# A change to a kernel

A Trainium2 kernel in raw Bass. Each change is traced through the code before it is run; then its result is given, and at the end why.

## The inputs

From the reference program:

~~~python
D_MODEL = 1024
BATCH = 1
SEQ = 256
DEPTH = 2
CHUNK = 64
POOL_WIDTH = D_MODEL // 4
POOL_WINDOWS = (2, 4, 8, 16)
POOL_GROUPS = len(POOL_WINDOWS)
POOL_GROUP_DIM = POOL_WIDTH // POOL_GROUPS
CONV_WIDTH = D_MODEL // 4
CONV_KERNEL = 31
ATTN_HEADS = 8
HEAD_DIM = 64
ATTN_WIDTH = ATTN_HEADS * HEAD_DIM
N_BRANCH = 3
Q_BLOCK = 128
D_FF = 2816
N_EXPERTS = 8
TOP_K = 2
D_FF_EXPERT = 3584
EPS = 1e-6
N_DENSE = (DEPTH + 1) // 2
N_MOE = DEPTH // 2
OFF_POOL = 0
OFF_CONV = OFF_POOL + POOL_WIDTH
OFF_Q = OFF_CONV + 2 * CONV_WIDTH
OFF_K = OFF_Q + ATTN_WIDTH
OFF_V = OFF_K + ATTN_WIDTH
OFF_F = OFF_V + ATTN_WIDTH
OFF_G = OFF_F + ATTN_HEADS
IN_COLS = OFF_G + N_BRANCH * D_MODEL
kernel_name = "hybrid_pool_conv_fox_moe_trunk"
_drawn_inputs = setup_inputs
def setup_inputs(seed: int = 0) -> dict:
    key = jax.random.key(seed)
    ks = jax.random.split(key, 32)
    L, D = DEPTH, D_MODEL
    nrm = lambda k, shape, fan_in: jax.random.normal(k, shape, jnp.float32) * (fan_in ** -0.5)
    gain = lambda k, shape: 1.0 + 0.05 * jax.random.normal(k, shape, jnp.float32)
    small = lambda k, shape: 0.02 * jax.random.normal(k, shape, jnp.float32)
    return {
        "x": jax.random.normal(ks[0], (BATCH, SEQ, D), jnp.float32),
        "g_mix": gain(ks[1], (L, D)),
        "w_in": nrm(ks[2], (L, D, IN_COLS), D),
        "b_gate": small(ks[3], (L, N_BRANCH * D)),
        "b_forget": jax.random.uniform(ks[4], (L, ATTN_HEADS), jnp.float32, 1.0, 6.0),
        "pool_w": nrm(ks[5], (L, POOL_GROUPS, POOL_GROUP_DIM, POOL_GROUP_DIM), POOL_GROUP_DIM),
        "pool_scale": gain(ks[6], (L, POOL_WIDTH)),
        "conv_w": nrm(ks[7], (L, CONV_KERNEL, CONV_WIDTH), CONV_KERNEL),
        "conv_b": small(ks[8], (L, CONV_WIDTH)),
        "conv_ln_g": gain(ks[9], (L, CONV_WIDTH)),
        "conv_ln_b": small(ks[10], (L, CONV_WIDTH)),
        "q_norm_g": gain(ks[11], (L, HEAD_DIM)),
        "k_norm_g": gain(ks[12], (L, HEAD_DIM)),
        "w_br_pool": nrm(ks[13], (L, POOL_WIDTH, D), POOL_WIDTH),
        "w_br_conv": nrm(ks[14], (L, CONV_WIDTH, D), CONV_WIDTH),
        "w_br_attn": nrm(ks[15], (L, ATTN_WIDTH, D), ATTN_WIDTH),
        "w_out": nrm(ks[16], (L, D, D), D),
        "g_ffn": gain(ks[17], (L, D)),
        "ffn_w1": nrm(ks[18], (N_DENSE, D, D_FF), D),
        "ffn_w3": nrm(ks[19], (N_DENSE, D, D_FF), D),
        "ffn_w2": nrm(ks[20], (N_DENSE, D_FF, D), D_FF),
        "router_w": nrm(ks[21], (N_MOE, D, N_EXPERTS), D),
        "exp_w1": nrm(ks[22], (N_MOE, N_EXPERTS, D, D_FF_EXPERT), D),
        "exp_w3": nrm(ks[23], (N_MOE, N_EXPERTS, D, D_FF_EXPERT), D),
        "exp_w2": nrm(ks[24], (N_MOE, N_EXPERTS, D_FF_EXPERT, D), D_FF_EXPERT),
    }
def setup_inputs(seed=0):
    import zlib
    import numpy as np
    out = dict(_drawn_inputs(seed))
    spreads = {}
    factors = {'b_gate': 2.678, 'conv_ln_b': 2.748, 'k_norm_g': 3.007}
    for name, (base, spread) in spreads.items():
        noise = np.random.default_rng([zlib.crc32(name.encode()), seed]).standard_normal(out[name].shape)
        drawn = base * np.exp(spread * noise) if base else spread * noise
        out[name] = __import__('jax').numpy.asarray(drawn.astype(out[name].dtype))
    for name, factor in factors.items():
        out[name] = (out[name] * factor).astype(out[name].dtype)
    return out
~~~

## The kernel

This version passes the check below. Parts that the changes do not touch are left out, as marked.

~~~python
from contextlib import ExitStack
import numpy as np
import concourse.bass as bass
from concourse import mybir
F32 = mybir.dt.float32
F32R = mybir.dt.float32r
I32 = mybir.dt.int32
U32 = mybir.dt.uint32
ALU = mybir.AluOpType
ACT = mybir.ActivationFunctionType
AX_X = mybir.AxisListType.X
P = 128
D = 1024
KC = D // P
S = 256
TT = S // P
DEPTH = 2
HEADS = 8
HD = 64
# ... lines 20 to 30 left out
RING = 6
PIECE = 2048
C_IDENT, C_HALVES, C_UPTO, C_ONES, C_AFTER, C_BEFORE, C_MASK, C_IOTA, C_POOL = range(9)
N_CONST = C_POOL + 3 * len(WINDOWS)
A_GMIX, A_GFFN, A_BGATE, A_PSCALE, A_CONVW, A_CONVB, A_LNG, A_LNB, A_QG, A_KG, A_BF = (
    0, 8, 16, 40, 42, 104, 106, 108, 110, 111, 112)
A_EPS, A_EPS64, A_POOLW, A_WF, A_ROUTER = 120, 121, 122, 378, 442
N_PARAM = A_ROUTER + 56 + P
SMALL = 2 * KC * 8 - 8 + P
P_CONV, P_Q, P_K, P_V, P_POOL, P_GATE, P_BRPOOL, P_BRCONV, P_BRATTN, P_OUT = 0, 2, 4, 6, 8, 9, 21, 22, 23, 25
MIX_PIECES = 29
DENSE_BLOCKS = D_FF // S
# ... lines 43 to 48 stand in the diff
UNITS = 37
ACT_UNITS = [1, 6, 7, 8] + list(range(9, 21))
DVE_UNITS = [0, 2, 3, 4, 5] + list(range(21, 37))
UNIT_PIECE = list(range(21)) + [21] * 4 + [22] * 4 + [23] * 2 + [24] * 2 + list(range(25, 29))
UNIT_BANK = [0, 1, 2, 4, 5, 0, 1, 2, 5] + [u % 3 for u in range(9, UNITS)]
# ... lines 54 to 60 stand in the diff
LOW_ORDER = {0: 1, 4: 2, 5: 3, 6: 4, 2: 5, 7: 6}
def pieces_of_mixer(l, w_in, w_br_pool, w_br_conv, w_br_attn, w_out):
    win = w_in[l].rearrange("(k p) n -> p k n", p=P)
    wout = w_out[l].rearrange("(k p) n -> p k n", p=P)
    attn = w_br_attn[l].rearrange("(k p) n -> p k n", p=P)
    columns = [OFF_CONV, OFF_CONV + 256, OFF_Q, OFF_Q + 256, OFF_K, OFF_K + 256, OFF_V, OFF_V + 256, OFF_POOL]
    columns += [OFF_G + 256 * i for i in range(12)]
    out = [(win[:, :, c:c + 256], KC) for c in columns]
    out += [(w_br_pool[l].rearrange("(k p) n -> p k n", p=P), 2), (w_br_conv[l].rearrange("(k p) n -> p k n", p=P), 2)]
    out += [(attn[:, :, 512 * i:512 * i + 512], 4) for i in range(2)]
    out += [(wout[:, :, 256 * i:256 * i + 256], KC) for i in range(4)]
    assert len(out) == MIX_PIECES
    return out
def trunk(nc, xt, consts, params, w_in, w_br_pool, w_br_conv, w_br_attn, w_out,
          ffn_w1, ffn_w3, ffn_w2, exp_w1, exp_w3, exp_w2, out):
    with ExitStack() as ctx:
        def sb(name, shape, dt=F32):
            return ctx.enter_context(nc.sbuf_tensor(name, shape, dt))
        def sem(name):
            return ctx.enter_context(nc.semaphore(name))
        bank = [ctx.enter_context(nc.psum_tensor(f"bank{i}", [P, 512], F32)) for i in range(8)]
# ... lines 82 to 86 left out
        hf = sb("h_full", [P, KC, S])
# ... lines 88 to 98 left out
        with ExitStack() as mix:
            def mb(name, shape, dt=F32):
                return mix.enter_context(nc.sbuf_tensor(name, shape, dt))
# ... lines 102 to 112 left out
            vt = mb("vt", [P, TT, 512])
# ... lines 114 to 116 left out
            nlf = mb("neg_log_forget", [P, TT, 64])
            sel8 = mb("head_rows", [P, 8], F32R)
            prob = mb("prob", [P, 2, 384])
            probT = mb("probT", [P, 384])
        yf = cs
        attn = rt[:, S:2 * S], rinv[:, S:2 * S]
        qk = hf
# ... lines 124 to 144 stand in the diff
        permC = sb("perm_copy", [P, TT, P])
        permT = sb("perm_t", [P, S], F32R)
        perm = sb("perm", [P, TT, P], F32R)
        lg = sb("lg", [P, TT, 8])
        top = sb("top", [P, TT, 8])
        topi = sb("topi", [P, TT, 8], U32)
        topf = sb("topf", [P, TT, 8])
        wt = sb("wt", [P, 4, TT])
        pick = sb("pick", [P, 2, TT, 8])
        tmp8 = sb("tmp8", [P, TT, 8])
        cnt = sb("cnt", [P, 6, 8])
        over = sb("over", [P, EXTRA_JOBS, 8])
        jobs = sb("jobs", [P, 3, TT, 12])
        jobf = sb("jobf", [P, 16])
        jobi = sb("jobi", [P, 16], I32)
        gcol = sb("gate_column", [P, TT])
        gslot = sb("gate_of_slot", [P, 1])
# ... lines 162 to 174 left out
        raw_in = [sem(f"raw_in{i}") for i in range(RING)]
# ... lines 176 to 179 left out
        ident = C(C_IDENT)
# ... lines 181 to 184 left out
        def unit_ready(eng, l, u):
            if UNIT_LAST[u]:
                eng.wait_ge(s["used"], BASE[l] + UNIT_PIECE[u] + 1)
            else:
                eng.wait_ge(s["unit_part"], PARTS * l + UNIT_LAST[:u + 1].count(False))
# ... lines 190 to 196 left out
        def load_piece(sp, c, r, src, k):
            if not (isinstance(r, int) and c < RING):
                sp.wait_ge(s["used"], num(c - RING + 1, r))
            sp.dma_start(fold(raw[c % RING][:], k), src).then_inc(raw_in[c % RING], 16)
        def split_high(act, c, r=0):
            act.wait_ge(raw_in[c % RING], 16 * (c // RING + 1) if isinstance(r, int) else r * 16 + 16 * (c // RING + 1))
            nc.scalar.activation(wh[c % RING][:], raw[c % RING][:], ACT.Copy).then_inc(s["high_done"], 1)
        def split_low(dve, c, r=0):
            dve.wait_ge(s["high_done"], num(c + 1, r))
            nc.vector.tensor_tensor(wl[c % RING][:], raw[c % RING][:], wh[c % RING][:].bitcast(F32),
                                    ALU.subtract).then_inc(s["split_done"], 1)
        def take_piece(pe, c, r=0, k=KC):
            pe.wait_ge(s["split_done"], num(c + 1, r))
            return fold(wh[c % RING][:], k), fold(wl[c % RING][:], k)
        def products(pe, dst, terms, start=True, stop=True):
            for i, (lh, ll, rh, rl) in enumerate(terms):
                pe.matmul(dst, lh, rh, start=start and i == 0, stop=False)
                pe.matmul(dst, lh, rl, start=False, stop=False)
                last = pe.matmul(dst, ll, rh, start=False, stop=stop and i == len(terms) - 1)
            return last
        block = ctx.enter_context(nc.Block())
        @block.sync
        def _(sp):
            for m in range(4):
                sp.dma_start(xT[:, 2 * m:2 * m + 2, :], xt[:, 2 * m:2 * m + 2, :]).then_inc(x_in[m], 16)
            sp.dma_start(par[:], params).then_inc(s["par_in"], 16)
# ... lines 223 to 225 left out
            for l in range(DEPTH):
                for n, (src, k) in enumerate(pieces_of_mixer(l, w_in, w_br_pool, w_br_conv, w_br_attn, w_out)):
                    load_piece(sp, BASE[l] + n, 0, src, k)
                    if l == 0 and n == 1:
                        sp.dma_start(cst[:], consts).then_inc(s["const_in"], 16)
                if l == 0:
                    load_piece(sp, DENSE0, 0, d1[:, :, 0:S], KC)
                    load_piece(sp, DENSE0 + 1, 0, d3[:, :, 0:S], KC)
                    with sp.Fori(0, (DENSE_BLOCKS - 1) // 2) as i:
                        for u in range(2):
                            c = DENSE0 + 2 + 3 * u
                            at = bass.ds(i * (2 * S) + (u + 1) * S, S)
                            load_piece(sp, c, i, d1[:, :, at], KC)
                            load_piece(sp, c + 1, i, d3[:, :, at], KC)
                            load_piece(sp, c + 2, i, d2[bass.ds(i * 2 + u, 1)].rearrange("b p k n -> (b p) k n"), 2)
                    load_piece(sp, DENSE0 + DENSE_PIECES - 1, 0, d2[DENSE_BLOCKS - 1], 2)
            e1 = exp_w1[0].rearrange("e (k p) n -> e p k n", p=P)
            e3 = exp_w3[0].rearrange("e (k p) n -> e p k n", p=P)
# ... lines 244 to 262 stand in the diff
            with sp.Fori(1, njobs) as j:
                job(j, sp.value_load(jobi[0:1, bass.ds(j, 1)], min_val=0, max_val=EXPERTS - 1))
            for q in range(4):
                sp.wait_ge(s["m_add"], njobs * 4 + (q + 1))
                t, c = q // 2, 512 * (q % 2)
                sp.dma_start(out[0, t * P:t * P + P, c:c + 512], xacc[:, t, c:c + 512]).then_inc(s["stored"], 16)
            sp.wait_ge(s["stored"], 64)
        @block.gpsimd
        def _(pool):
            for l in range(DEPTH):
# ... lines 273 to 276 left out
                for m in range(4):
                    pool.wait_ge(s["unit_used_dve"], len(DVE_UNITS) * l + DVE_UNITS.index(25 + m) + 1)
                    dst = hf[:, 2 * m:2 * m + 2, :]
                    nc.gpsimd.tensor_tensor(dst, dst, gate[:, 8 + 2 * m:8 + 2 * m + 2, :],
                                            ALU.add).then_inc(s["two_merged"], 1)
        @block.scalar
        def _(act):
# ... lines 284 to 289 left out
            def norm(nn, ahead=()):
# ... lines 291 to 295 left out
                for g in range(4):
                    act.wait_ge(s["norm_h"], 8 * nn + 2 * g + 2)
                    nc.scalar.activation(hH[:, 2 * g:2 * g + 2, :], hf[:, 2 * g:2 * g + 2, :],
                                         ACT.Copy).then_inc(s["h_high_done"], 1)
                for c in ahead[1:]:
                    split_high(act, c)
            def mixer(l):
# ... lines 303 to 322 left out
                for n in range(3, MIX_PIECES):
                    if 16 <= n <= 23:
# ... lines 325 to 328 left out
                        nc.scalar.activation(probT[:], bank[6][:, 0:384], ACT.Copy).then_inc(s["prob_t_out"], 1)
# ... lines 330 to 336 left out
                    if n == 5:
                        nc.scalar.activation(identr[:], ident, ACT.Copy).then_inc(s["consts_r"], 1)
                        nc.scalar.activation(maskr[:], C(C_MASK), ACT.Copy).then_inc(s["consts_r"], 1)
                    if n == 13:
                        act.wait_ge(s["pooled_ready"], l + 1)
                        nc.scalar.activation(pooled, fold(bank[3][:], 2), ACT.Copy).then_inc(s["pool_in_ready"], 1)
                    if n == 15:
                        act.wait_ge(s["y_full"], 2 * l + 1)
                        nc.scalar.activation(yH[:, 0:2, :], yf[:], ACT.Copy).then_inc(s["y_high_done"], 1)
                    if n >= 18 and n <= 24 and n % 2 == 0:
                        c = (n - 18) // 2
                        act.wait_ge(s["values_copied"], 4 * l + c + 1)
                        nc.scalar.activation(yH[:, 4 + c, :], attn[c % 2], ACT.Copy).then_inc(s["y_high_done"], 1)
# ... lines 350 to 356 left out
                    if n == 23:
# ... lines 358 to 360 left out
                        nc.scalar.activation(yH[:, 2:4, :], yf[:], ACT.Copy).then_inc(s["y_high_done"], 1)
# ... lines 362 to 379 left out
                    if 9 <= n <= 11:
                        u = n - 3
                        unit_ready(act, l, u)
                        dst = pt_ if u == P_POOL else vt[:, :, 256 * (u - P_V):256 * (u - P_V) + 256]
                        nc.scalar.activation(dst, fold(bank[UNIT_BANK[u]][:], 2), ACT.Copy).then_inc(s["unit_used_act"], 1)
                    if n == 11:
                        act.wait_ge(s["bias_sum"], l + 1)
                        nc.scalar.activation(crow[0:64, :], bank[6][0:64, 0:384], ACT.Copy).then_inc(s["bias_high"], 1)
                    if 12 <= n <= 23:
                        gate_out(n - 3)
                    if n >= 17 and n <= 23 and n % 2 == 1:
# ... lines 391 to 394 left out
                        nc.scalar.activation(attn[c % 2], bank[7][:, 0:S], ACT.Copy).then_inc(s["values_copied"], 1)
# ... lines 396 to 406 left out
            def dense():
                norm(1)
                def block_steps(par_, before, last=False):
                    act.wait_ge(s["used"], before * 3 + (DENSE0 + 2) - last)
                    nc.scalar.activation(sl[:], bank[par_][:], ACT.Silu).then_inc(s["d_silu"], 1)
                    act.wait_ge(s["d_mult"], before + 1)
                    nc.scalar.activation(gH2 if last else gH[:], gu[:], ACT.Copy).then_inc(s["d_high"], 1)
# ... lines 414 to 426 left out
            def experts():
                norm(3)
                split_high(act, MOE0)
                split_high(act, MOE0 + 1)
                for f in range(8):
                    act.wait_ge(s["fill"], f + 1)
                    dst = (htH if f < 4 else htL)[:, f % 4 // 2, 512 * (f % 2):512 * (f % 2) + 512]
                    nc.scalar.activation(dst, bank[f % 7][:], ACT.Copy).then_inc(s["fill_act"], 1)
                for f in range(8, 12):
                    act.wait_ge(s["fill"], f + 1)
                    dst = xacc[:, f % 4 // 2, 512 * (f % 2):512 * (f % 2) + 512]
                    nc.scalar.activation(dst, bank[f % 7][:], ACT.Copy).then_inc(s["fill_act"], 1)
                split_high(act, MOE0 + 2)
                act.wait_ge(s["r_lg"], 1)
                nc.scalar.activation(wt[:, 1, :], wt[:, 0, :], ACT.Exp).then_inc(s["r_exp"], 1)
                def gather_out(g, count):
                    act.wait_ge(s["m_gather"], count + g + 1)
                    dst = (hgH if g < 2 else hgL)[:, 4 * (g % 2):4 * (g % 2) + 4, :]
                    nc.scalar.activation(dst, fold(bank[GATHER_BANKS[g]][:], 4), ACT.Copy).then_inc(s["m_gout"], 1)
                def y_out(j):
                    act.wait_ge(s["used"], j * JOB_PIECES + MOE0)
                    act.wait_ge(s["m_ptout"], j * 2 + 2)
# ... lines 449 to 460 stand in the diff
                    r0, c = j * EXP_BLOCKS, MOE0
                    if not isinstance(j, int):
                        for k in range(3):
# ... lines 464 to 488 stand in the diff
                with act.Fori(1, njobs) as j:
                    job(j)
                y_out(njobs)
            act.wait_ge(s["ones_set"], 1)
            for m in range(4):
                squares(0, m)
            act.wait_ge(s["par_in"], 16)
            for l in range(DEPTH):
                nc.scalar.activation(half[:], A(l, A_BGATE, 24), ACT.Copy, scale=0.5).then_inc(s["wf_high"], 1)
                nc.scalar.activation(wfH[:], A(l, A_WF, SMALL), ACT.Copy).then_inc(s["wf_high"], 1)
# ... lines 499 to 501 left out
        def _(dve):
# ... lines 503 to 508 left out
            def norm(nn):
# ... lines 510 to 512 left out
                def low(g):
                    dve.wait_ge(s["h_high_done"], 4 * nn + g + 1)
                    nc.vector.tensor_tensor(hL[:, 2 * g:2 * g + 2, :], hf[:, 2 * g:2 * g + 2, :],
                                            hH[:, 2 * g:2 * g + 2, :].bitcast(F32),
                                            ALU.subtract).then_inc(s["h_low_done"], 1)
                for k in range(KC):
                    nc.vector.scalar_tensor_tensor(
                        out=hf[:, k, :], in0=xT[:, k, :], scalar=A(nn // 2, (A_GMIX, A_GFFN)[nn % 2] + k),
                        in1=rinv[:, 0:S], op0=ALU.mult, op1=ALU.mult).then_inc(s["norm_h"], 1)
# ... lines 522 to 524 left out
            def mixer(l):
# ... lines 526 to 542 left out
                nc.vector.scalar_tensor_tensor(out=fg[:, 1, :], in0=fg[:, 0, :], scalar=-1.0, in1=fg[:, 0, :],
                                               op0=ALU.mult, op1=ALU.max).then_inc(s["f_soft"], 1)
# ... lines 545 to 566 left out
                def head_norm(h):
# ... lines 568 to 570 left out
                    for t, (a, z) in enumerate(((0, 128), (128, 384))):
                        nc.vector.tensor_scalar(prob[:, h % 2, a:z], prob[:, h % 2, a:z], pinv[:, h % 2, t:t + 1],
                                                None, ALU.mult).then_inc(s["prob_done"], 1)
                def branch(u):
                    br, m = divmod(u - 21, 4)
                    unit_ready(dve, l, u)
                    dst = hf[:, 2 * m:2 * m + 2, :]
# ... lines 578 to 582 left out
                    if br == 2:
                        dve.wait_ge(s["unit_used_dve"], len(DVE_UNITS) * l + DVE_UNITS.index(u) + 1)
                        dve.wait_ge(s["two_merged"], 4 * l + m + 1)
                        nc.vector.tensor_tensor(dst, dst, g, ALU.add).then_inc(s["merged"], 1)
                def residual(u):
                    m = u - 33
                    unit_ready(dve, l, u)
                    if m == 0:
                        step(nc.vector.tensor_tensor(xT[:, 1, :], xT[:, 1, :], bank[4][:, S:2 * S], ALU.add))
                        stepped()
                        nc.vector.tensor_tensor(xT[:, 0, :], xT[:, 0, :], bank[UNIT_BANK[u]][:, 0:S],
                                                ALU.add).then_inc(s["unit_used_dve"], 1)
                        return
                    nc.vector.tensor_tensor(xT[:, 2 * m:2 * m + 2, :], xT[:, 2 * m:2 * m + 2, :],
                                            fold(bank[UNIT_BANK[u]][:], 2), ALU.add).then_inc(s["unit_used_dve"], 1)
                def merged_low(m):
                    dve.wait_ge(s["merged_high"], 4 * l + m + 1)
                    nc.vector.scalar_tensor_tensor(
                        out=hL[:, 2 * m:2 * m + 2, :], in0=hf[:, 2 * m:2 * m + 2, :], scalar=0.5,
                        in1=hH[:, 2 * m:2 * m + 2, :].bitcast(F32), op0=ALU.mult,
                        op1=ALU.subtract).then_inc(s["merged_low"], 1)
                def y_low_attn(c):
                    dve.wait_ge(s["y_high_done"], 6 * l + HIGH_ORDER[4 + c])
                    nc.vector.tensor_tensor(yL[:, 4 + c, :], attn[c % 2], yH[:, 4 + c, :].bitcast(F32),
                                            ALU.subtract).then_inc(s["y_low_done"], 1)
                for n in range(3, MIX_PIECES):
# ... lines 609 to 683 left out
                    if n == 7:
                        dve.wait_ge(s["act_step"], 2 * l + 2)
                        dve.wait_ge(s["nlf_zero"], l + 1)
                        for at in (0, 32):
                            nc.vector.tensor_tensor(nlf[:, :, at:at + 8], fg[:, 3, :].rearrange("p (t h) -> p t h", t=TT),
                                                    fg[:, 4, :].rearrange("p (t h) -> p t h", t=TT),
                                                    ALU.subtract).then_inc(s["nlf_in"], 1)
                        nc.vector.tensor_tensor(sel8[:], ident[:, 0:8], ident[:, 32:40],
                                                ALU.add).then_inc(s["head_rows"], 1)
                    if n == 11:
                        dve.wait_ge(s["bias_high"], l + 1)
                        nc.vector.tensor_tensor(crow[32:64, :], bank[6][32:64, 0:384], crow[32:64, :].bitcast(F32),
                                                ALU.subtract).then_inc(s["bias_low"], 1)
# ... lines 697 to 706 left out
            def dense():
                norm(1)
                nc.vector.memset(zero[:].bitcast(F32), 0.0).then_inc(s["zeros"], 1)
                def block_steps(par_, before, last=False):
# ... lines 711 to 713 left out
                    nc.vector.tensor_tensor(gu[:], sl[:], bank[2 + par_][:], ALU.mult).then_inc(s["d_mult"], 1)
                    dve.wait_ge(s["d_high"], before + 1)
                    nc.vector.tensor_tensor(gL2 if last else gL[:], gu[:], (gH2 if last else gH[:]).bitcast(F32),
                                            ALU.subtract).then_inc(s["d_low"], 1)
# ... lines 718 to 728 left out
                for m in range(4):
# ... lines 730 to 733 left out
                    nc.vector.tensor_tensor(xT[:, 2 * m:2 * m + 2, :], xT[:, 2 * m:2 * m + 2, :], fold(bank[4 + m][:], 2),
                                            ALU.add).then_inc(s["d_res"], 1)
                dve.wait_ge(s["d_res"], 4)
            def route():
# ... lines 738 to 751 left out
                nc.vector.tensor_tensor(wt[:, 0, :], top[:, :, 1], top[:, :, 0], ALU.subtract).then_inc(s["r_lg"], 1)
# ... lines 753 to 760 left out
                nc.vector.tensor_tensor(sel, pick[:, 0], pick[:, 1], ALU.add).then_inc(s["r_pick"], 1)
                split_low(dve, MOE0 + 1)
                dve.wait_ge(s["r_rank"], 1)
                nc.vector.tensor_copy(jobs[:, 1, :, 0:8], bank[7][:, 32:48].rearrange("p (t e) -> p t e", t=TT)).then_inc(s["tables"], 1)
# ... lines 765 to 767 left out
            def job_table():
# ... lines 769 to 795 left out
                for k in range(EXTRA_JOBS):
                    for q in range(3):
                        step(nc.vector.tensor_tensor(tmp8[:], jobs[:, q, :, 0:8],
                                                     over[:, k, :].unsqueeze(1).to_broadcast([P, TT, 8]), ALU.mult))
                        stepped()
                        step(nc.vector.tensor_reduce(jobs[:, q, :, 8 + k:9 + k], tmp8[:], AX_X, ALU.add))
                        stepped()
                step(nc.vector.tensor_scalar(jobs[:, 1, :, 8:8 + EXTRA_JOBS], jobs[:, 1, :, 8:8 + EXTRA_JOBS], -float(P), None, ALU.add))
                step(nc.vector.tensor_copy(jobf[:, 0:8], iota8))
                step(nc.vector.tensor_scalar(jobf[:, 8:8 + EXTRA_JOBS], cnt[:, 3, 0:EXTRA_JOBS], -1.0, 16.0, ALU.mult, ALU.add))
                step(nc.vector.tensor_scalar(jobf[:, 12:13], cnt[:, 5, 0:1], float(EXPERTS), None, ALU.add))
                stepped()
                step(nc.vector.tensor_scalar(jobf[:, 8:8 + EXTRA_JOBS], jobf[:, 8:8 + EXTRA_JOBS], float(EXPERTS - 1), None, ALU.min))
                stepped()
                nc.vector.tensor_copy(jobi[:], jobf[:]).then_inc(s["jobs_ready"], 1)
            def make_perm(q, dst, j):
                for t in range(TT):
                    nc.vector.tensor_scalar(dst[:, t, :], C(C_IOTA), jobs[:, 1, t, bass.ds(j, 1)], jobs[:, q, t, bass.ds(j, 1)],
                                            ALU.is_equal, ALU.mult).then_inc(s["m_perm"], 1)
# ... lines 815 to 821 stand in the diff
                nc.vector.memset(ysH[:].bitcast(F32), 0.0).then_inc(s["m_yhigh"], 2)
                nc.vector.memset(ysL[:].bitcast(F32), 0.0).then_inc(s["m_ylow"], 2)
                route()
                split_low(dve, MOE0 + 2)
# ... lines 826 to 838 stand in the diff
                        nc.vector.scalar_tensor_tensor(
                            out=ysL[:, 512 * h:512 * h + 512], in0=bank[2 + h][:], scalar=gslot[:],
                            in1=ysH[:, 512 * h:512 * h + 512].bitcast(F32), op0=ALU.mult,
                            op1=ALU.subtract).then_inc(s["m_ylow"], 1)
                def job(j):
                    r0, c = j * EXP_BLOCKS, MOE0
                    for k in range(3 if isinstance(j, int) else 0, 4):
# ... lines 846 to 881 stand in the diff
                with dve.Fori(1, njobs) as j:
                    job(j)
                y_low(njobs)
                for q in range(4):
                    add_rows(njobs * 4, q)
            nc.vector.memset(warm[:], 1.0).then_inc(s["ones_set"], 1)
# ... lines 888 to 891 left out
            for l in range(DEPTH):
                dve.wait_ge(s["wf_high"], 2 * l + 2)
                nc.vector.tensor_tensor(wfL[:], A(l, A_WF, SMALL), wfH[:].bitcast(F32), ALU.subtract).then_inc(s["wf_low"], 1)
# ... lines 895 to 897 left out
        def _(pe):
# ... lines 899 to 912 left out
            def small_turn(b, at, count, name):
                pe.wait_ge(s["f_copied"], count)
# ... lines 915 to 922 left out
            def channel_unit(l, u, H, L, act_h, act_l, columns, between=None):
                bank_free(l, u)
                K = H.shape[1]
# ... lines 926 to 934 left out
            def mixer(l):
# ... lines 936 to 1003 left out
                for n in range(P_BRPOOL):
                    H, L = take_piece(pe, b + n)
# ... lines 1006 to 1040 left out
                for n in range(P_BRPOOL, P_OUT):
                    first, K, units = {P_BRPOOL: (0, 2, 4), P_BRCONV: (2, 2, 4), P_BRATTN: (4, 4, 2), P_BRATTN + 1: (4, 4, 2)}[n]
                    need = {P_BRPOOL: LOW_ORDER[0], P_BRCONV: LOW_ORDER[2], P_BRATTN: 6, P_BRATTN + 1: 6}[n]
                    pe.wait_ge(s["y_low_done"], 6 * l + need)
                    H, L = take_piece(pe, b + n, 0, K)
# ... lines 1046 to 1048 left out
                for n in range(P_OUT, MIX_PIECES):
# ... lines 1050 to 1052 left out
                    H, L = take_piece(pe, b + n)
# ... lines 1054 to 1072 left out
            def dense():
                def up(c, r, b, first=False):
                    H, L = take_piece(pe, c, r)
                    for m in range(2):
                        for k in range(KC):
                            if first and m == 0 and k % 2 == 0:
                                pe.wait_ge(s["h_low_done"], 4 + k // 2 + 1)
                            ins = products(pe, bank[b][:, m * S:m * S + S], [
                                (H[:, k, m * P:m * P + P], L[:, k, m * P:m * P + P], hH[:, k, :], hL[:, k, :])],
                                start=k == 0, stop=k == KC - 1)
                    ins.then_inc(s["used"], 1)
                def down(c, r, count, stop=False):
                    gh, gl = (gH2, gL2) if stop else (gH, gL)
                    H, L = take_piece(pe, c, r, 2)
                    pe.wait_ge(s["d_low"], count)
                    for m in range(KC):
                        ins = products(pe, bank[4 + m // 2][:, (m % 2) * S:(m % 2) * S + S], [
                            (H[:, k, m * P:m * P + P], L[:, k, m * P:m * P + P],
                             gh[:, k * S:k * S + S], gl[:, k * S:k * S + S]) for k in range(2)],
                            start=False, stop=stop and m % 2 == 1)
                        if stop and m in (1, 3, 5):
                            ins.then_inc(s["d_y"], 1)
                    ins.then_inc(s["used"], 1)
# ... lines 1096 to 1109 left out
            def experts():
                small_h(bank[7][:, S:2 * S], 64, 3)
                for f in range(12):
                    src = (hH, hL, xT)[f // 4]
                    if f >= 7:
                        pe.wait_ge(s["fill_act"], f - 6)
                    if f == 4:
                        small_turn(7, 0, 3, "r_logits")
                    t, half_ = f % 4 // 2, f % 2
                    for k in range(4):
                        a = src[:, 4 * half_ + k, t * P:t * P + P]
                        ins = pe.transpose(bank[f % 7][:, k * P:k * P + P], a if f >= 8 else a.bitcast(F32), ident)
                    ins.then_inc(s["fill"], 1)
                pe.wait_ge(s["r_pick"], 1)
                sel = [jobs[:, 0, t, 0:8] for t in range(TT)]
# ... lines 1125 to 1127 left out
                pe.matmul(bank[7][:, 64:72], C(C_ONES), sel[0], start=True, stop=False)
                pe.matmul(bank[7][:, 64:72], C(C_ONES), sel[1], start=False, stop=True).then_inc(s["r_rank"], 1)
                def gather(g):
                    src = htH if g < 2 else htL
                    for k in range(4):
                        ch = 4 * (g % 2) + k
                        for t in range(TT):
# ... lines 1135 to 1164 stand in the diff
                        ins.then_inc(s["m_comb"], 1)
                pe.wait_ge(s["fill_act"], 8)
                pe.wait_ge(s["m_perm"], 2)
                for g in range(4):
                    gather(g)
                pe.wait_ge(s["fill_act"], 12)
# ... lines 1171 to 1208 stand in the diff
                with pe.Fori(1, njobs) as j:
                    job(j)
                pe.wait_ge(s["m_yhigh"], njobs * 2 + 2)
                pe.wait_ge(s["m_ylow"], njobs * 2 + 2)
                pe.wait_ge(s["m_ptout"], njobs * 2 + 2)
                combine(njobs * 4)
# ... lines 1215 to 1233 left out
def layer_params(i, l):
# ... lines 1235 to 1251 left out
    for g in range(4):
        lo, at = HD * (g % 2), A_POOLW + P * (g // 2) + HD * (g % 2)
# ... lines 1254 to 1275 left out
~~~

## The check

Each version is built for the chip and then run in the instruction-level simulator with its race detector on. The run must end, and the outputs must be finite and agree with the reference within bounds. A version can fail by a data race, a semaphore race, a deadlock, NaN or inf, wrong values, a read of memory that it has not written, or a refusal by the build. The simulator fills memory that was never written with NaN and refuses most reads of bytes that still belong to an earlier tile.

## Change 1, to the kernel above

~~~diff
--- before.py
+++ after.py
@@ -43,6 +43,7 @@
 DENSE_PIECES = 3 * DENSE_BLOCKS
 EXP_BLOCKS = D_EXP // 512
 JOB_PIECES = 6 * EXP_BLOCKS
+WIDE = 3
 BASE = [0, MIX_PIECES + DENSE_PIECES]
 DENSE0 = MIX_PIECES
 MOE0 = BASE[1] + MIX_PIECES
@@ -54,7 +55,9 @@
 UNIT_BEFORE = [max((v for v in range(u) if UNIT_BANK[v] == UNIT_BANK[u]), default=None) for u in range(UNITS)]
 UNIT_LAST = [u + 1 == UNITS or UNIT_PIECE[u + 1] != UNIT_PIECE[u] for u in range(UNITS)]
 PARTS = UNIT_LAST.count(False)
-GATHER_BANKS = (5, 6, 7, 0)
+GATHER_BANKS = (0, 5, 1, 6)
+COMBINE_BANKS = (5, 4, 6, 7)
+TURN_BANKS = (4, 7)
 TAPS_AT = {4: 6, 5: 6, 6: 1, 7: 1, 8: 1, 9: 1, 10: 8, 11: 8, 12: 6, 13: 5, 14: 5, 15: 4}
 TAPS_AHEAD = {12: 2, 13: 3, 14: 2, 15: 3}
 HIGH_ORDER = {0: 1, 4: 2, 5: 3, 6: 4, 2: 5, 7: 6}
@@ -124,21 +127,27 @@
         qsq = gate[:, 20:24, :].rearrange("p a b -> p (a b)").rearrange("p (u n) -> p u n", u=2)
         pt_ = gate[:, 18:20, :]
         pooled = gate[:, 16:18, :]
-        zero = sb("zero", [P, 512], F32R)
-        sl = sb("sl", [P, 512])
-        gu = sb("gu", [P, 512])
-        sb("fill_g", [P, 16])
-        gH = sb("g_high", [P, 512], F32R)
-        gL = sb("g_low", [P, 512], F32R)
+        with ExitStack() as dense_:
+            def db(name, shape, dt=F32):
+                return dense_.enter_context(nc.sbuf_tensor(name, shape, dt))
+            zero = db("zero", [P, 512], F32R)
+            sl = db("sl", [P, 512])
+            gu = db("gu", [P, 512])
+            db("fill_g", [P, 16])
+            gH = db("g_high", [P, 512], F32R)
+            gL = db("g_low", [P, 512], F32R)
+            gH2 = db("g_high_last", [P, 512], F32R)[:]
+            gL2 = db("g_low_last", [P, 512], F32R)[:]
+        slE = hf[:, 0:4, :].rearrange("p a b -> p (a b)")
+        guE = hf[:, 4:8, :].rearrange("p a b -> p (a b)")
+        sb("fill_ht", [P, 16])
         htH = sb("ht_high", [P, TT, D], F32R)
         htL = sb("ht_low", [P, TT, D], F32R)
         sb("fill_hg", [P, 16])
-        gH2 = htL[:, 0, 0:512]
-        gL2 = htL[:, 0, 512:1024]
         hgH = sb("hg_high", [P, KC, P], F32R)
         hgL = sb("hg_low", [P, KC, P], F32R)
-        geH = sb("ge_high", [P, 512], F32R)
-        geL = sb("ge_low", [P, 512], F32R)
+        geH = sb("ge_high", [P, 1024], F32R)
+        geL = sb("ge_low", [P, 1024], F32R)
         xacc = sb("xacc", [P, TT, D])
         ysH = sb("ys_high", [P, D], F32R)
         ysL = sb("ys_low", [P, D], F32R)
@@ -244,19 +253,23 @@
             e2 = exp_w2[0].rearrange("e (b k p) n -> e b p k n", p=P, k=2)
             def job(j, e):
                 one = bass.ds(e, 1)
-                def up(c, r, fb):
-                    for w, k0 in ((e1, 0), (e1, 4), (e3, 0), (e3, 4)):
-                        load_piece(sp, c, r, w[one, :, k0:k0 + 4, fb].rearrange("e p k n -> (e p) k n"), 4)
+                def up(c, w, kn, f0, n):
+                    for k0 in range(0, KC, kn):
+                        load_piece(sp, c, r0, w[one, :, k0:k0 + kn, f0:f0 + n].rearrange("e p k n -> (e p) k n"), kn)
                         c += 1
-                def down(c, r, b):
-                    for u in range(2):
-                        load_piece(sp, c + u, r, e2[one, bass.ds(b + u, 1)].rearrange("e b p k n -> (e b p) k n"), 2)
-                up(MOE0, j * EXP_BLOCKS, bass.ds(0, 512))
-                with sp.Fori(0, EXP_BLOCKS - 1) as i:
-                    r = j * EXP_BLOCKS + i
-                    up(MOE0 + 4, r, bass.ds(i * 512 + 512, 512))
-                    down(MOE0 + 8, r, i * 2)
-                down(MOE0 + JOB_PIECES - 2, j * EXP_BLOCKS, 2 * (EXP_BLOCKS - 1))
+                    return c
+                def down(c, b, n):
+                    for u in range(n):
+                        load_piece(sp, c + u, r0, e2[one, b + u:b + u + 1].rearrange("e b p k n -> (e b p) k n"), 2)
+                    return c + n
+                r0 = j * EXP_BLOCKS
+                c = up(MOE0, e1, 4, 0, 512)
+                c = up(c, e3, 4, 0, 512)
+                for i in range(WIDE):
+                    c = up(c, e1, 2, 1024 * i + 512, 1024)
+                    c = up(c, e3, 2, 1024 * i + 512, 1024)
+                    c = down(c, 4 * i - 2, 4) if i else down(c, 0, 2)
+                down(c, 4 * WIDE - 2, 4)
             job(0, 0)
             sp.wait_ge(s["jobs_ready"], 1)
             njobs = sp.value_load(jobi[0:1, 12:13], min_val=EXPERTS, max_val=EXPERTS + EXTRA_JOBS)
@@ -449,12 +462,12 @@
                     for h in range(2):
                         nc.scalar.activation(ysH[:, 512 * h:512 * h + 512], bank[2 + h][:], ACT.Copy,
                                              scale=gslot[:]).then_inc(s["m_yhigh"], 1)
-                def t_high(count):
+                def t_high(count, a):
                     act.wait_ge(s["m_t"], count)
-                    nc.scalar.activation(geH[:], bank[4][:], ACT.Copy).then_inc(s["m_high"], 1)
-                def silu(up_done):
+                    nc.scalar.activation(geH[:, 512 * a:512 * a + 512], bank[TURN_BANKS[a]][:], ACT.Copy).then_inc(s["m_high"], 1)
+                def silu(up_done, a):
                     act.wait_ge(s["used"], up_done)
-                    nc.scalar.activation(sl[:], bank[0][:], ACT.Silu).then_inc(s["m_silu"], 1)
+                    nc.scalar.activation(slE[:, 512 * a:512 * a + 512], bank[(0, 5)[a]][:], ACT.Silu).then_inc(s["m_silu"], 1)
                 for g in range(4):
                     gather_out(g, 0)
                 def job(j):
@@ -464,25 +477,32 @@
                             split_high(act, c + k, r0)
                         y_out(j)
                     split_high(act, c + 3, r0)
-                    silu(j * JOB_PIECES + (MOE0 + 2))
-                    split_high(act, c + 4, r0)
-                    split_high(act, c + 5, r0)
-                    with act.Fori(0, EXP_BLOCKS - 1) as i:
-                        r = j * EXP_BLOCKS + i
-                        split_high(act, c + 6, r)
-                        split_high(act, c + 7, r)
-                        split_high(act, c + 8, r)
-                        t_high(r + 1)
-                        silu(r * RING + (MOE0 + 6))
-                        split_high(act, c + 9, r)
-                        split_high(act, c + 10, r)
-                        split_high(act, c + 11, r)
-                    t_high(j * EXP_BLOCKS + EXP_BLOCKS)
+                    silu(j * JOB_PIECES + (MOE0 + 2), 0)
+                    c += 4
+                    for i in range(WIDE):
+                        for k in range(2):
+                            split_high(act, c + k, r0)
+                        if i == WIDE - 1:
+                            act.wait_ge(s["m_permt"], j + 1)
+                            nc.scalar.activation(permT[:], bank[4][:, 0:S], ACT.Copy).then_inc(s["m_ptout"], 1)
+                            nc.scalar.activation(gslot[:], bank[4][:, S:S + 1], ACT.Copy).then_inc(s["m_ptout"], 1)
+                        for k in range(2, 7):
+                            split_high(act, c + k, r0)
+                        for a in range(2 if i else 1):
+                            t_high(r0 + (2 * i + a if i else 1), a)
+                        for a in range(2):
+                            silu(j * JOB_PIECES + (c + 4), a)
+                        for k in range(7, 12 if i else 10):
+                            split_high(act, c + k, r0)
+                        c += 12 if i else 10
+                    split_high(act, c, r0)
+                    split_high(act, c + 1, r0)
+                    for a in range(2):
+                        t_high(r0 + 2 * WIDE + a, a)
                     for g in range(4):
                         gather_out(g, j * 4 + 4)
-                    act.wait_ge(s["m_permt"], j + 1)
-                    nc.scalar.activation(permT[:], bank[1][:, 0:S], ACT.Copy).then_inc(s["m_ptout"], 1)
-                    nc.scalar.activation(gslot[:], bank[1][:, S:S + 1], ACT.Copy).then_inc(s["m_ptout"], 1)
+                    split_high(act, c + 2, r0)
+                    split_high(act, c + 3, r0)
                 job(0)
                 act.wait_ge(s["jobs_ready"], 1)
                 njobs = act.value_load(jobi[0:1, 12:13], min_val=EXPERTS, max_val=EXPERTS + EXTRA_JOBS)
@@ -815,7 +835,7 @@
             def add_rows(count, q):
                 dve.wait_ge(s["m_comb"], count + q + 1)
                 dst = xacc[:, q // 2, 512 * (q % 2):512 * (q % 2) + 512]
-                nc.vector.tensor_tensor(dst, dst, bank[(4, 7, 5, 6)[q]][:], ALU.add).then_inc(s["m_add"], 1)
+                nc.vector.tensor_tensor(dst, dst, bank[COMBINE_BANKS[q]][:], ALU.add).then_inc(s["m_add"], 1)
             def experts():
                 norm(3)
                 nc.vector.memset(permT[:].bitcast(F32), 0.0).then_inc(s["m_ptout"], 2)
@@ -826,13 +846,16 @@
                 job_table()
                 stepped()
                 dve.wait_ge(s["fill_act"], 12)
-                def mult(count, up_done):
+                def mult(count, up_done, a):
                     dve.wait_ge(s["used"], up_done)
                     dve.wait_ge(s["m_silu"], count)
-                    nc.vector.tensor_tensor(gu[:], sl[:], bank[1][:], ALU.mult).then_inc(s["m_mult"], 1)
-                def t_low(count):
+                    nc.vector.tensor_tensor(guE[:, 512 * a:512 * a + 512], slE[:, 512 * a:512 * a + 512], bank[(1, 6)[a]][:],
+                                            ALU.mult).then_inc(s["m_mult"], 1)
+                def t_low(count, a):
                     dve.wait_ge(s["m_high"], count)
-                    nc.vector.tensor_tensor(geL[:], bank[4][:], geH[:].bitcast(F32), ALU.subtract).then_inc(s["m_low"], 1)
+                    ge = slice(512 * a, 512 * a + 512)
+                    nc.vector.tensor_tensor(geL[:, ge], bank[TURN_BANKS[a]][:], geH[:, ge].bitcast(F32),
+                                            ALU.subtract).then_inc(s["m_low"], 1)
                 def y_low(j):
                     for h in range(2):
                         dve.wait_ge(s["m_yhigh"], j * 2 + (h + 1))
@@ -846,36 +869,41 @@
                         split_low(dve, c + k, r0)
                     if not isinstance(j, int):
                         y_low(j)
-                    split_low(dve, c + 4, r0)
-                    mult(r0 + 1, j * JOB_PIECES + (MOE0 + 4))
-                    split_low(dve, c + 5, r0)
+                    c += 4
+                    split_low(dve, c, r0)
+                    mult(r0 + 1, j * JOB_PIECES + (MOE0 + 4), 0)
                     add_rows(j * 4, 0)
-                    def middle(i, at=None):
-                        r = j * EXP_BLOCKS + i
-                        split_low(dve, c + 6, r)
-                        split_low(dve, c + 7, r)
-                        if at == 0:
-                            add_rows(j * 4, 1)
-                        elif at == 1:
-                            add_rows(j * 4, 3)
-                        split_low(dve, c + 8, r)
-                        t_low(r + 1)
-                        split_low(dve, c + 9, r)
-                        mult(r + 2, r * RING + (MOE0 + 8))
-                        split_low(dve, c + 10, r)
-                        if at == 0:
-                            add_rows(j * 4, 2)
-                        elif at == 1:
+                    split_low(dve, c + 1, r0)
+                    for i in range(WIDE):
+                        for k in range(0 if i else 2, 6):
+                            split_low(dve, c + k, r0)
+                            if i == 0 and k == 2:
+                                add_rows(j * 4, 1)
+                            elif i == 0 and k == 4:
+                                add_rows(j * 4, 2)
+                            elif i == 1 and k == 1:
+                                add_rows(j * 4, 3)
+                        for a in range(2 if i else 1):
+                            t_low(r0 + (2 * i + a if i else 1), a)
+                        for k in range(6, 10):
+                            split_low(dve, c + k, r0)
+                        for a in range(2):
+                            mult(r0 + (2 * i + 2 + a), j * JOB_PIECES + (c + 8), a)
+                        if i:
+                            split_low(dve, c + 10, r0)
+                        if i == 1:
                             make_perm(0, perm, j + 1)
-                        elif at == 2:
                             make_perm(0, permC, j)
                             nc.vector.tensor_copy(gcol[:].unsqueeze(2), jobs[:, 2, :, bass.ds(j, 1)]).then_inc(s["m_gate"], 1)
-                        split_low(dve, c + 11, r)
-                    for i in range(3):
-                        middle(i, i)
-                    with dve.Fori(3, EXP_BLOCKS - 1) as i:
-                        middle(i)
-                    t_low(j * EXP_BLOCKS + EXP_BLOCKS)
+                        if i:
+                            split_low(dve, c + 11, r0)
+                        c += 12 if i else 10
+                    split_low(dve, c, r0)
+                    split_low(dve, c + 1, r0)
+                    for a in range(2):
+                        t_low(r0 + 2 * WIDE + a, a)
+                    split_low(dve, c + 2, r0)
+                    split_low(dve, c + 3, r0)
                 job(0)
                 dve.wait_ge(s["jobs_ready"], 1)
                 njobs = dve.value_load(jobi[0:1, 12:13], min_val=EXPERTS, max_val=EXPERTS + EXTRA_JOBS)
@@ -1135,30 +1163,38 @@
                             ins = pe.matmul(bank[GATHER_BANKS[g]][:, k * P:k * P + P], src[:, t, ch * P:ch * P + P],
                                             perm[:, t, :], start=t == 0, stop=t == TT - 1)
                     ins.then_inc(s["m_gather"], 1)
-                def up(c, r, b):
-                    for half_ in range(2):
-                        H, L = take_piece(pe, c + half_, r, 4)
-                        ins = products(pe, bank[b][:], [
-                            (hgH[:, 4 * half_ + k, :], hgL[:, 4 * half_ + k, :], H[:, k, :], L[:, k, :]) for k in range(4)],
-                            start=half_ == 0, stop=half_ == 1)
+                def up(c, r, banks, kn):
+                    for k0 in range(0, KC, kn):
+                        H, L = take_piece(pe, c, r, kn)
+                        for a, b in enumerate(banks):
+                            f = slice(512 * a, 512 * a + 512)
+                            ins = products(pe, bank[b][:], [
+                                (hgH[:, k0 + k, :], hgL[:, k0 + k, :], H[:, k, f], L[:, k, f]) for k in range(kn)],
+                                start=k0 == 0, stop=k0 + kn == KC)
                         ins.then_inc(s["used"], 1)
-                def turn(count):
-                    pe.wait_ge(s["m_mult"], count)
-                    for k in range(4):
-                        ins = pe.transpose(bank[4][:, k * P:k * P + P], gu[:, k * P:k * P + P], ident)
-                    ins.then_inc(s["m_t"], 1)
-                def down(c, r, count, start=False, stop=False):
-                    pe.wait_ge(s["m_low"], count)
-                    for half_ in range(2):
-                        H, L = take_piece(pe, c + half_, r, 2)
+                        c += 1
+                    return c
+                def turn(count, halves):
+                    for a in range(halves):
+                        pe.wait_ge(s["m_mult"], count + a)
+                        for k in range(4):
+                            ins = pe.transpose(bank[TURN_BANKS[a]][:, k * P:k * P + P],
+                                               guE[:, 512 * a + k * P:512 * a + k * P + P], ident)
+                        ins.then_inc(s["m_t"], 1)
+                def down(c, r, count, halves, start=False, stop=False):
+                    for u in range(2 * halves):
+                        pe.wait_ge(s["m_low"], count + u // 2)
+                        H, L = take_piece(pe, c, r, 2)
                         for n in range(2):
                             ins = products(pe, bank[2 + n][:], [
-                                (geH[:, (2 * half_ + k) * P:(2 * half_ + k) * P + P], geL[:, (2 * half_ + k) * P:(2 * half_ + k) * P + P],
+                                (geH[:, (2 * u + k) * P:(2 * u + k) * P + P], geL[:, (2 * u + k) * P:(2 * u + k) * P + P],
                                  H[:, k, 512 * n:512 * n + 512], L[:, k, 512 * n:512 * n + 512]) for k in range(2)],
-                                start=start and half_ == 0, stop=stop and half_ == 1)
+                                start=start and u == 0, stop=stop and u == 2 * halves - 1)
                         ins.then_inc(s["used"], 1)
+                        c += 1
+                    return c
                 def combine(count):
-                    for q, b in enumerate((4, 7, 5, 6)):
+                    for q, b in enumerate(COMBINE_BANKS):
                         for y in (ysH, ysL):
                             ins = pe.matmul(bank[b][:], permT[:, (q // 2) * P:(q // 2) * P + P],
                                             y[:, 512 * (q % 2):512 * (q % 2) + 512], start=y is ysH, stop=y is ysL)
@@ -1171,38 +1207,40 @@
                 def job(j):
                     r0, c = j * EXP_BLOCKS, MOE0
                     pe.wait_ge(s["m_gout"], j * 4 + 4)
-                    up(c, r0, 0)
-                    up(c + 2, r0, 1)
+                    c = up(c, r0, (0,), 4)
+                    c = up(c, r0, (1,), 4)
                     pe.wait_ge(s["m_yhigh"], j * 2 + 2)
                     pe.wait_ge(s["m_ylow"], j * 2 + 2)
                     pe.wait_ge(s["m_ptout"], j * 2 + 2)
                     combine(j * 4)
-                    def middle(i, first=False):
-                        r = j * EXP_BLOCKS + i
-                        pe.wait_ge(s["m_silu"], r + 1)
-                        up(c + 4, r, 0)
-                        if first:
+                    for i in range(WIDE):
+                        if i == WIDE - 1:
+                            pe.wait_ge(s["m_perm"], j * 4 + 6)
+                            pe.wait_ge(s["m_gate"], j + 1)
+                            for t in range(TT):
+                                pe.transpose(bank[4][:, t * P:t * P + P], permC[:, t, :], ident)
+                            for t in range(TT):
+                                ins = pe.matmul(bank[4][:, S:S + 1], permC[:, t, :], gcol[:, t:t + 1],
+                                                start=t == 0, stop=t == TT - 1)
+                            ins.then_inc(s["m_permt"], 1)
+                        pe.wait_ge(s["m_silu"], r0 + (2 * i + 1))
+                        if i == 0:
                             pe.wait_ge(s["m_add"], j * 4 + 1)
-                        turn(r + 1)
-                        up(c + 6, r, 1)
-                        down(c + 8, r, r + 1, start=first)
-                    middle(0, first=True)
-                    with pe.Fori(1, EXP_BLOCKS - 1) as i:
-                        middle(i)
-                    turn(j * EXP_BLOCKS + EXP_BLOCKS)
-                    pe.wait_ge(s["m_perm"], j * 4 + 4)
+                        c = up(c, r0, (0, 5), 2)
+                        if i < 2:
+                            pe.wait_ge(s["m_add"], j * 4 + (2, 4)[i])
+                        if i == WIDE - 1:
+                            pe.wait_ge(s["m_ptout"], j * 2 + 4)
+                        turn(r0 + (2 * i if i else 1), 2 if i else 1)
+                        if i == 0:
+                            pe.wait_ge(s["m_add"], j * 4 + 3)
+                        c = up(c, r0, (1, 6), 2)
+                        c = down(c, r0, r0 + (2 * i if i else 1), 2 if i else 1, start=i == 0)
+                    turn(r0 + 2 * WIDE, 2)
                     pe.wait_ge(s["m_silu"], r0 + EXP_BLOCKS)
-                    pe.wait_ge(s["m_add"], j * 4 + 4)
                     for g in range(4):
                         gather(g)
-                    pe.wait_ge(s["m_perm"], j * 4 + 6)
-                    for t in range(TT):
-                        ins = pe.transpose(bank[1][:, t * P:t * P + P], permC[:, t, :], ident)
-                    pe.wait_ge(s["m_gate"], j + 1)
-                    for t in range(TT):
-                        ins = pe.matmul(bank[1][:, S:S + 1], permC[:, t, :], gcol[:, t:t + 1], start=t == 0, stop=t == TT - 1)
-                    ins.then_inc(s["m_permt"], 1)
-                    down(c + JOB_PIECES - 2, r0, j * EXP_BLOCKS + EXP_BLOCKS, stop=True)
+                    down(c, r0, r0 + 2 * WIDE, 2, stop=True)
                 job(0)
                 pe.wait_ge(s["jobs_ready"], 1)
                 njobs = pe.value_load(jobi[0:1, 12:13], min_val=EXPERTS, max_val=EXPERTS + EXTRA_JOBS)
~~~

### Trace

1. The diff in order.
 - Constants: `WIDE = 3`, `GATHER_BANKS = (0, 5, 1, 6)`, `COMBINE_BANKS = (5, 4, 6, 7)`, `TURN_BANKS = (4, 7)`.
 - SBUF: dense buffers go into a nested stack that closes. `gH2`, `gL2` get their own tiles. `slE`, `guE` are views of `hf`. `geH`, `geL` grow to 1024 columns.
 - Sync: one 512-wide block, then three 1024-wide ones; the inner Fori goes.
 - ACT: `t_high`, `silu` take a half index; the `permT`/`gslot` copy moves to bank 4 at i = 2.
 - DVE: `mult`, `t_low` by halves, `add_rows` and `make_perm` rescheduled.
 - PE: `up` over two banks, `turn`, `down` by halves; the perm transposes move earlier.

2. Piece counts. `EXP_BLOCKS` is 3584/512 = 7, so `JOB_PIECES` is 42. Sync issues 2+2, then 4+4+2, 4+4+4, 4+4+4, then 4: total 42. Columns are 512 + 3·1024 = 3584. The `e2` blocks are 0–1, 2–5, 6–9, 10–13, which makes 14 of 256 rows. A piece is 2·1024 = 2048 columns, equal to `PIECE`. These agree.

3. Semaphore counts per job. `m_silu`, `m_mult`, `m_t`, `m_high` and `m_low` each rise by 1 + 2·3 = 7. ACT at i = 0 waits for `m_t` 1, at i = 1 for 2 and 3, at i = 2 for 4 and 5, at the end for 6 and 7; PE's `turn` uses the same numbers. `m_perm` is 2 at the start and rises by 4, so `j * 4 + 6` is reached by DVE's i = 1 trip. `m_ptout` starts at 2 and reaches `j * 2 + 4` at i = 2. All match.

4. Can the ring of six deadlock? At i = 0 ACT splits c..c+6 before `t_high(1)`. Loading c+6 needs piece c used, and PE's `up` uses it before the turn. DVE splits c+4 before `add_rows` 2, so PE's `m_add` 3 arrives. At i = 2 ACT splits c and c+1, then waits for `m_permt`; PE gets there after the i = 1 `down`, whose pieces ACT has split already and DVE splits after `make_perm`. At the end PE gathers before `down`, and ACT drains the gathers before its last two splits. No cycle appears.

5. Reuse of SBUF halves. Does `silu` overwrite `slE` while `mult` still reads it? ACT has passed `t_high` of the same half, whose `m_t` follows PE's wait on `m_mult`. `guE` is rewritten only after `t_low`, which follows `m_high` and hence the transposes. `geH` is written after an `m_t` that comes behind the earlier `down` on PE, and the Trainium skill states that matmuls complete in program order. As for `hf`, its last norm read gives `hL`, which PE's fills and gathers precede in the chain up to `used`; the first `silu` is later.

6. Banks inside a job. `up` into 0 and 5 waits for `m_silu` 2i+1; 1 and 6 follow the `m_mult` waits of `turn`. Bank 5 waits for `m_add` 1, bank 4 for 2, bank 6 for 3, bank 7 for 4, as `COMBINE_BANKS` orders them. The perm transposes in bank 4 follow the `down` that waited for both `m_low`. The next turn waits for `m_ptout`. The end-of-job gather follows `m_silu` r0+7 and `m_mult` r0+7. The final combine into 5 and 6 follows `m_yhigh`, which ACT raises after `gather_out`. Closed.

7. Dense overlay. The region before `gH2` keeps its offsets, and `gH2`, `gL2` now lie at columns 2576–3600. The mixer tiles there and the first layer-1 writers are left out. The expert buffers are written after norm 3, whose input needs the whole mixer. Nothing printed contradicts this.

8. The first gathers, before job 0. The fill writes `bank[f % 7]`: f = 7 in bank 0, f = 8 in bank 1, f = 9 in bank 2, f = 10 in bank 3, f = 11 in bank 4; banks 5 and 6 hold f = 5 and 6. PE then has `pe.wait_ge(s["fill_act"], 8)`, `pe.wait_ge(s["m_perm"], 2)`, four gathers, and only afterwards `pe.wait_ge(s["fill_act"], 12)`. With the old banks 5, 6, 7, 0 a count of 8 covered every fill concerned. Now g = 2 writes bank 1, which still carries f = 8; its copy into `xacc` raises `fill_act` to 9. Is 9 implied by anything before?

9. Candidates for that order. PE's own f = 11 waits for `fill_act` 5. `m_perm` 2 comes from DVE. In the printed route DVE waits for `split_low(dve, MOE0 + 1)`, whose ACT half precedes the fills, and for `r_rank`, which comes from PE. `split_low(dve, MOE0 + 2)` would order it, since ACT does that split after f = 11, but it comes after `route()`. DVE's wait for `fill_act` 12 is later still, after `job_table()`. A wait on `r_exp` would also order it, as Exp is behind the fills on ACT; its place is left out. So is the first `make_perm` call; the `tables` increment near the end of route suggests it stands there. On the printed lines nothing makes PE's write of bank 1 follow ACT's read of f = 8. The Trainium skill says PSUM is guarded by bank × quadrant, and PE writing while ACT reads one is an error.

10. Bank 7 at start. Route's columns there are next overwritten by combine of job 0, which follows `split_done` for MOE0+3, made by DVE after `job_table()`. That closes.

11. Weighing. The steady-state schedule holds up. The one open access is gather g = 2 into bank 1 under a wait of 8 where 9 is needed; only a left-out `r_exp` wait before the first permutation, or a later place for that permutation, would order it. The forecast is an unordered PSUM access, with a pass if that hidden wait sits early.

Verdict before the run: it fails with a data race (chance of passing: 42 in 100).

### Result

The version failed with a data race.

~~~text
PsumBankConflict: PSUM bank conflict (core 0): PE WRITE(bank1) and the earlier Activation READ(bank1) both use PSUM bank 1, partitions 0-31, and nothing orders them: the earlier instruction is Activation instruction #334 and engine PE is only synchronized with Activation instructions through #333.
Prior Instruction I-1255 : ACT Activation wait:S[fill]>=9 out=[dt.float32@xacc_set:[[2048, 128], [1, 512]]] in=[dt.float32@bank1_set:[[512, 128], [1, 512]], 0, 1, 0] func=ActivationFunctionType.Copy  update:S[fill_act]++1
Current Instruction I-7014 :  PE Matmult out=[dt.float32@bank1_set:[[512, 128], [1, 128]]] in=[dt.float32r@perm_set:[[256, 128], [1, 128]], dt.float32r@ht_low_set:[[2048, 128], [1, 128]]] start_tensor_calc=True stop_tensor_calc=False tile_size=(128, 128) tile_position=(0, 0) 
~~~

## Trying a fix

Step 8 found it. ACT I-1255 waits for `fill` 9, so it is the f = 8 copy out of bank 1. PE I-7014 reads `ht_low`: gather g = 2 under `fill_act` 8. Synchronization through #333 misses #334 by one. `GATHER_BANKS` set this off; the wait must count 9.

~~~diff
--- before.py
+++ after.py
@@ -1200,5 +1200,5 @@
                                             y[:, 512 * (q % 2):512 * (q % 2) + 512], start=y is ysH, stop=y is ysL)
                         ins.then_inc(s["m_comb"], 1)
-                pe.wait_ge(s["fill_act"], 8)
+                pe.wait_ge(s["fill_act"], 9)
                 pe.wait_ge(s["m_perm"], 2)
                 for g in range(4):
~~~

Count 9 covers the copies of f = 7 in bank 0 and f = 8 in bank 1, and those of banks 5 and 6. PE has issued every fill by then, and ACT needs only `fill` 9 for that copy, so no cycle arises. The banks used in job 0 follow the wait for 12. The first fault stopped the run before the new job schedule, which may hide another, but steps 2 to 6 found that schedule ordered. Chance of passing: 77 in 100.

The patched version passed the check.

The pass confirms that a count of 9 closes the only reported conflict and that the job schedule behind it runs clean in the simulator; the patched version was not run on a chip. It cures the fault. Gathers g = 0 and g = 1 now also wait for the f = 8 copy, which their banks 0 and 5 do not need, so that possible overlap is given up. Change 1 otherwise stands whole.

## Why change 1 failed

The rule that decides the case is the bank × quadrant rule of the Trainium skill's PSUM page: TensorE may not write a bank while ScalarE reads the same quadrant, so something has to order the two.

Before the change the gather banks were `(5, 6, 7, 0)`. The highest copy needed there was f = 7, so the wait for 8 covered it.

On a chip the values could be wrong. The skill says an overlapping TensorE write and ScalarE read raises `PSUM_COLLISION` and mostly returns wrong data, and an early write could put gathered values into `xacc`. Whether the two would meet in time on a chip was not run.

The trace in hindsight. Step 8 decided it, with its question whether 9 is implied by anything before: nothing implies it.

Step 4 is false in "whose pieces ACT has split already and DVE splits after `make_perm`". The i = 1 `down` takes c+8 to c+11; DVE splits c+8, c+9 and c+10 before `make_perm` and only c+11 after it. The step's conclusion survives.

Step 5 has an order reversed in "which PE's fills and gathers precede". Fills f = 4 to 7 read `hL`, so they come after the norm's read of `hf` that gives `hL`, and the gathers come after the fills. Its conclusion, that the first `silu` is later, survives.

Step 9 left open the `r_exp` wait and the place of the first `make_perm`, both on left-out lines. The result settles that doubt: whatever they hold, PE had no order with the f = 8 copy. Step 7 also rested on left-out mixer lines; the patched version, which keeps that layout, met no fault there.

To carry over. When a change reassigns PSUM banks but keeps a counted wait, recompute for each new bank the last copy that reads it and compare that copy's count with the wait.
